# A change to a kernel

A Trainium2 kernel in raw Bass. Each change is traced through the code before it is run; then its result is given, and at the end why.

## The inputs

From the reference program:

~~~python
D_MODEL = 1024
BATCH = 1
SEQ = 512
DEPTH = 1
MEM_LEN = 256
ATT_W = D_MODEL // 2
ATT_HD = 64
ATT_HEADS = ATT_W // ATT_HD
DILATED = ((128, 1), (512, 4), (2048, 16))
BLK = 128
ML_W = D_MODEL // 2
ML_HEADS = 4
ML_HD = ML_W // ML_HEADS
CHUNK = 128
CONV_K = 4
MIX_W = ATT_W + ML_W
SPLITS = [ATT_W, 2 * ATT_W, 3 * ATT_W, 3 * ATT_W + 2 * ML_W, 3 * ATT_W + 3 * ML_W, 3 * ATT_W + 4 * ML_W]
W_IN = 3 * ATT_W + 4 * ML_W + 2 * ML_HEADS
XA_HEADS = 4
XA_HD = D_MODEL // XA_HEADS
D_FF = ((8 * D_MODEL // 3 + 255) // 256) * 256
REL_BUCKETS = 32
REL_MAX_DIST = 2048
ALPHA = (2 * DEPTH) ** 0.25
BETA = (8 * DEPTH) ** -0.25
LN_EPS = 1e-5
NEG = -1e30
kernel_name = 'hymba_dilated_mlstm_macaron_deepnorm'
_drawn_inputs = setup_inputs
def setup_inputs(seed: int = 0) -> dict:
    key = jax.random.key(seed)
    ks = jax.random.split(key, 20)
    f32 = jnp.float32
    nrm = lambda k, shape, scale: jax.random.normal(k, shape, f32) * scale
    return {
        'x': nrm(ks[0], (BATCH, SEQ, D_MODEL), 1.0),
        'mem': nrm(ks[1], (BATCH, MEM_LEN, D_MODEL), 1.0),
        'rel_bias': nrm(ks[2], (REL_BUCKETS, ATT_HEADS), 0.1),
        'ln_g': 1.0 + nrm(ks[3], (DEPTH, 4, D_MODEL), 0.02),
        'ln_b': nrm(ks[4], (DEPTH, 4, D_MODEL), 0.02),
        'ffn_w_gate': nrm(ks[5], (DEPTH, 2, D_MODEL, D_FF), D_MODEL ** -0.5),
        'ffn_w_up': nrm(ks[6], (DEPTH, 2, D_MODEL, D_FF), D_MODEL ** -0.5),
        'ffn_w_down': nrm(ks[7], (DEPTH, 2, D_FF, D_MODEL), BETA * D_FF ** -0.5),
        'w_in': nrm(ks[8], (DEPTH, D_MODEL, W_IN), D_MODEL ** -0.5),
        'conv_w': nrm(ks[9], (DEPTH, CONV_K, 2 * ML_W), CONV_K ** -0.5),
        'conv_b': nrm(ks[10], (DEPTH, 2 * ML_W), 0.02),
        'ig_bias': nrm(ks[11], (DEPTH, ML_HEADS), 0.1),
        'fg_bias': jnp.linspace(3.0, 6.0, ML_HEADS, dtype=f32)[None] + nrm(ks[12], (DEPTH, ML_HEADS), 0.1),
        'ml_norm_g': 1.0 + nrm(ks[13], (DEPTH, ML_W), 0.02),
        'w_out': nrm(ks[14], (DEPTH, MIX_W, D_MODEL), BETA * MIX_W ** -0.5),
        'xq_w': nrm(ks[15], (DEPTH, D_MODEL, D_MODEL), D_MODEL ** -0.5),
        'xkv_w': nrm(ks[16], (DEPTH, D_MODEL, 2 * D_MODEL), D_MODEL ** -0.5),
        'xo_w': nrm(ks[17], (DEPTH, D_MODEL, D_MODEL), BETA * D_MODEL ** -0.5),
    }
def setup_inputs(seed=0):
    import zlib
    import numpy as np
    out = dict(_drawn_inputs(seed))
    spreads = {}
    factors = {'rel_bias': 8.0, 'conv_b': 8.0, 'ig_bias': 8.0, 'ml_norm_g': 8.0}
    for name, (base, spread) in spreads.items():
        noise = np.random.default_rng([zlib.crc32(name.encode()), seed]).standard_normal(out[name].shape)
        drawn = base * np.exp(spread * noise) if base else spread * noise
        out[name] = __import__('jax').numpy.asarray(drawn.astype(out[name].dtype))
    for name, factor in factors.items():
        out[name] = (out[name] * factor).astype(out[name].dtype)
    return out
~~~

## The kernel

This version passes the check below. Parts that the changes do not touch are left out, as marked.

~~~python
import math
from contextlib import ExitStack
import concourse.bass as bass
from concourse import mybir
F32 = mybir.dt.float32
F32R = mybir.dt.float32r
ALU = mybir.AluOpType
ACT = mybir.ActivationFunctionType
AXX = mybir.AxisListType.X
P = 128
LN_EPS = 1e-5
MAX_F32 = 3.4e38
ALPHA = 2 ** 0.25
RAW = 3
SPL = 6
# ... lines 16 to 24 left out
        self.eng, self.sem, self.base, self.k = eng, sem, 0, 0
# ... lines 26 to 37 left out
def macaron_layer(nc, x, mem_cols, ln_g, ln_b, units, gate_cols, ig_bias, fg_bias, ml_g,
                  bias_by_key, lnm, conv_cols, g_rows, out):
    S, D = x.shape[1], x.shape[2]
    KT = D // P
    NB = S // P
    MB = mem_cols.shape[2] // P
# ... lines 44 to 56 left out
    assert (S, D, MB, MW // MH, KT, HD, CK) == (512, 1024, 2, P, 8, 64, 4)
# ... lines 58 to 66 left out
    U_XK = U_C2 + 4
    U_WO = U_XK + KT
# ... lines 69 to 90 left out
    with ctx:
        KB = 1024
# ... lines 93 to 96 left out
        def at(name, shape, offset, dt=F32):
            return nc.alloc_sbuf_tensor_at(name, shape, dt, offset=offset)
# ... lines 99 to 107 left out
        whi = [sb(f"whi{s}", [P, D], F32R) for s in range(SPL)]
        wlo = [sb(f"wlo{s}", [P, D], F32R) for s in range(SPL)]
# ... lines 110 to 135 left out
        hs_at = cursor[0]
        ar_at = hs_at + 24 * KB
        hhi = [at(f"hhi{s}", [P, S], hs_at + s * 4 * KB, F32R) for s in range(SPL)]
        hlo = [at(f"hlo{s}", [P, S], hs_at + s * 4 * KB + 2 * KB, F32R) for s in range(SPL)]
        wg_raw = at("wg_raw", [P, KT, GW], hs_at + 12 * KB)
        vs = [at(f"vs{j}", [P, AH, 2 * HD], (hs_at if j < 2 else ar_at) + 4 * j * KB, F32R) for j in range(NB)]
        memn = at("memn", [P, KT, MB * P], hs_at)
        gsp = at("gsp", [P, MH, S], hs_at + 8 * KB)
        gdiag = at("gdiag", [P, MH * NB, P], hs_at + 16 * KB)
        wb = [at(f"wb{s}", [P, S], hs_at + (8 + 2 * s) * KB) for s in range(2)]
        lg = [at(f"lg{s}", [P, S], hs_at + (18 + 2 * s) * KB) for s in range(3)]
        cursor[0] += 24 * KB
        ar = cursor[0]
        assert ar == ar_at
        XTF = [0, ar + 121 * KB // 2]
        xth = [at("xth0", [P, KT, S], ar, F32R), at("xth1", [P, KT, S], ar + 32 * KB, F32R),
               at("xth2", [P, KT, S], ar, F32R), at("xth3", [P, KT, S], XTF[1], F32R)]
        xtl = [at("xtl0", [P, KT, S], ar + 16 * KB, F32R), at("xtl1", [P, KT, S], ar + 48 * KB, F32R),
               at("xtl2", [P, KT, S], ar + 16 * KB, F32R), at("xtl3", [P, KT, S], XTF[1] + 16 * KB, F32R)]
        hb = [at("h0", [P, FT * S], ar + 32 * KB), at("h1", [P, FT * S], ar)]
        eg = [[at(f"eg0_{s}", [P, S], ar + (76 + 2 * s) * KB) for s in range(3)],
              [at(f"eg1_{s}", [P, S], ar + (44 + 2 * s) * KB) for s in range(3)]]
        mt = [None, at("mt1", [P, KT * S], ar), at("mt2", [P, KT * S], ar + 32 * KB)]
        r_ig, r_f, r_a = (at(f"gate_row{s}", [MH, S], ar + (2 + 2 * s) * KB) for s in range(3))
        r_e, r_one, r_sum = (at(f"gate_row{s}", [MH, S], hs_at + (12 + 2 * s) * KB) for s in range(3, 6))
        qk = [at(f"qk{s}", [P, S], ar + (16 + 2 * s) * KB) for s in range(4)]
        heads_at = [[ar + (24 + 2 * t) * KB for t in range(4)] + [ar + 78 * KB, ar + 80 * KB],
                    [ar + (16 + 2 * t) * KB for t in range(4)] + [hs_at + 12 * KB, hs_at + 14 * KB]]
# ... lines 164 to 169 stand in the diff
        pal = at("pal", [P, 3 * P], ar + 64 * KB + 1536, F32R)
        pbh = at("pbh", [P, NB, 2 * P], ar + 67 * KB, F32R)
        pbl = at("pbl", [P, NB, 2 * P], ar + 71 * KB, F32R)
        ob = [at(f"ob{s}", [P, NB, P], ar + (74 + 2 * s if s < 2 else 52 + 2 * s) * KB) for s in range(MH)]
        ew = [at(f"ew{s}", [P, S], ar + (78 + 2 * s) * KB) for s in range(2)]
        vx = at("vx", [P, NB, MH, P + 1], ar + 82 * KB)
        grow = at("grow", [MH, S], ar + 82 * KB + NB * MH * (P + 1) * 4)
        wg = at("wg", [P, KT, 64 + GW], ar + 82 * KB, F32R)
        mth = at("mth", [P, KT, MB * P], ar + 32 * KB, F32R)
        mtl = at("mtl", [P, KT, MB * P], ar + 40 * KB, F32R)
        km = at("km", [P, KT, MB * P], ar + 48 * KB)
        kmh = at("kmh", [P, KT, MB * P], gb_at, F32R)
        kml = at("kml", [P, KT, MB * P], ar + 48 * KB, F32R)
        xph = [at(f"xph{s}", [P, MB, S], ar + (56 + 4 * s) * KB, F32R) for s in range(2)]
        xpl = [at(f"xpl{s}", [P, MB, S], ar + (67 + 21 * s) * KB, F32R) for s in range(2)]
        xp = [at(f"xp{s}", [P, MB * P], ar + (64 + s) * KB) for s in range(3)]
        vmh = at("vmh", [P, MB, D], ar + 72 * KB, F32R)
        vml = at("vml", [P, MB, D], hs_at + 16 * KB, F32R)
        qxh = [at(f"qxh{s}", [P, S], ar + (80 + 2 * s) * KB, F32R) for s in range(4)]
        qxl = [at(f"qxl{s}", [P, S], ar + (40 + 2 * s) * KB, F32R) for s in range(4)]
        squares = [at(f"squares{n}", [P, D], ar + (64 if n < 2 else 32) * KB) for n in range(4)]
        centered = [at(f"centered{n}", [P, D], ar + (68 if n < 2 else 36) * KB) for n in range(4)]
        cursor[0] += 185 * KB // 2
        assert cursor[0] <= start + size, (cursor[0], start + size)
        ps = [ctx.enter_context(nc.psum_tensor(f"ps{b}", [P, 512], F32)) for b in range(8)]
        def sem(name):
            return ctx.enter_context(nc.semaphore(name))
# ... lines 197 to 209 left out
        unit_used = sem("unit_used")
# ... lines 211 to 244 left out
        tr_done = sem("tr_done")
        p_scaled = sem("p_scaled")
        p_hi_done = sem("p_hi_done")
        p_lo_done = sem("p_lo_done")
        v_lo_done = sem("v_lo_done")
        pv_done = sem("pv_done")
        part_done = sem("part_done")
        att_out = sem("att_out")
        ot_done = sem("ot_done")
        mt_ev = sem("mt_ev")
        conv_y = sem("conv_y")
        conv_tanh_done = sem("conv_tanh_done")
        conv_out = sem("conv_out")
        om_done = sem("om_done")
# ... lines 259 to 264 stand in the diff
        hvar_done = sem("hvar_done")
        hr_done = sem("hr_done")
        hn_done = sem("hn_done")
        mhi_done = sem("mhi_done")
        mlo_done = sem("mlo_done")
        xv_ev = sem("xv_ev")
        xv_lo_done = sem("xv_lo_done")
        xt_lo_done = sem("xt_lo_done")
        xk_ev = sem("xk_ev")
        xk_hi_done = sem("xk_hi_done")
        xk_lo_done = sem("xk_lo_done")
        xq_lo_done = sem("xq_lo_done")
        xq_ev = sem("xq_ev")
        xl_ready = sem("xl_ready")
        xm_done = sem("xm_done")
        xe_done = sem("xe_done")
        xp_done = sem("xp_done")
        xt_done = sem("xt_done")
        xt_ev = sem("xt_ev")
        xo_ready = sem("xo_ready")
        a_step = sem("a_step")
        v_step = sem("v_step")
        def transposed(n):
            i = n % NB
            p = ps[2 + n % 2][:, 0:(i + 1) * P]
            return p if i < 2 else p.rearrange("p (j c) -> p j c", c=P)
# ... lines 291 to 296 left out
        def _(sp):
# ... lines 298 to 307 left out
            for b in range(NB):
                for h in range(2):
                    c = slice(h * 512, h * 512 + 512)
# ... lines 311 to 314 left out
        def _(pool):
# ... lines 316 to 334 left out
            pool.wait_ge(unit_used, U_VA)
            pool.wait_ge(pool_ok, 2)
            for s in range(2):
                for e in range(2):
                    other = slice(HD - e * HD, P - e * HD)
# ... lines 340 to 345 left out
            def bias_masked(h):
                pool.wait_ge(wb_in[h % 2], 16 * (h // 2 + 1))
                nc.gpsimd.tensor_tensor(wb[h % 2][:, :], wb[h % 2][:, :], lnm_sb[:, :], ALU.add).then_inc(wb_ready, 1)
# ... lines 349 to 353 left out
            nc.gpsimd.memset(vx[:, :, :, :], 1.0).then_inc(pool_ok, 1)
            pool.wait_ge(rows_done, 1)
            pool.dma_start(g_rows, grow[:, :]).then_inc(g_out, 16)
            for h in range(2, AH):
                bias_in(h)
                bias_masked(h)
            pool.wait_ge(g_out, 16)
            pool.wait_ge(lg_done, NA)
            pool.dma_start(gsp[:, :, :], g_rows.partition_broadcast(P)).then_inc(gsp_in, 16)
            pool.wait_ge(gsp_in, 16)
            pool.wait_ge(tr_done, NA)
            nc.gpsimd.affine_select(out=gdiag[:, :, :], in_=gsp[:, :, :].rearrange("p h (b c) -> p (h b) c", b=NB),
                                    compare_op=ALU.is_ge, fill=1e30, base=0, pattern=[[0, MH * NB], [1, P]],
# ... lines 367 to 372 stand in the diff
            load_gb(2)
            pool.wait_ge(ln_done, NB * 3)
            load_gb(3)
        @block.tensor
        def _(pe):
            mm = nc.tensor.matmul
            def need(u, i=None):
                pe.wait_ge(lo_done, lin(u + 1, SPL, i))
            def three(dst, lh, ll, rh, rl, start, stop):
                mm(dst, lh, rh, start=start, stop=False)
                mm(dst, lh, rl, start=False, stop=False)
                return mm(dst, ll, rh, start=False, stop=stop)
            def cols_part(u, dst, xh, xl, k0, k1, rows=slice(None), used=True):
                s = u % SPL
                for k in range(k0, k1):
                    last = three(dst, whi[s][:, k * P:(k + 1) * P], wlo[s][:, k * P:(k + 1) * P],
                                 xh[:, k, rows], xl[:, k, rows], k == 0, k == KT - 1)
                if k1 == KT and used:
                    last.then_inc(unit_used, 1)
# ... lines 392 to 397 left out
            def ffn_up(n):
                u0, xh, xl = U_FFN[n], xth[3 * n], xtl[3 * n]
                def tile(f, i=None):
# ... lines 401 to 404 left out
                    cols_part(u0 + 2 * f, ps[bank][:, :], xh, xl, 0, KT)
                    need(u0 + 2 * f + 1, i)
                    cols_part(u0 + 2 * f + 1, ps[bank + 1][:, :], xh, xl, 0, KT)
                if n == 0:
                    cols = [slice(u * P, (u + 1) * P) for u in range(4)]
                    pe.wait_ge(first_hi_done, 1)
                    pe.wait_ge(xhi_done, 1)
                    for u in range(4):
                        mm(ps[u][:, :], whi[0][:, cols[u]], xh[:, 0, :], start=True, stop=False)
                    pe.wait_ge(first_lo_done, 1)
                    for u in range(4):
                        mm(ps[u][:, :], whi[0][:, cols[u]], xl[:, 0, :], start=False, stop=False)
                    need(0)
                    for u in range(4):
                        last = mm(ps[u][:, :], wlo[0][:, cols[u]], xh[:, 0, :], start=False, stop=False)
                    last.then_inc(unit_used, 1)
                    for k in range(1, KT):
                        need(k)
                        for u in range(4):
                            cols = slice(u * P, (u + 1) * P)
                            last = three(ps[u][:, :], whi[k % SPL][:, cols], wlo[k % SPL][:, cols],
                                         xh[:, k, :], xl[:, k, :], False, k == KT - 1)
                        last.then_inc(unit_used, 1)
                else:
                    pe.wait_ge(xlo_done, NB * 2 + 2)
                    for u in range(3):
                        need(u0 + u)
                        cols_part(u0 + u, ps[u][:, 0:256], xh, xl, 0, KT, slice(0, 256), False)
# ... lines 433 to 436 left out
                    for u in range(3):
                        cols_part(u0 + u, ps[u][:, 256:512], xh, xl, 0, KT, slice(256, 512))
                    need(u0 + 3)
                    cols_part(u0 + 3, ps[3][:, :], xh, xl, 0, KT)
# ... lines 441 to 445 left out
            def product(n, k, b, start, stop, halves=(0, 1)):
                u0, nk, h0 = DOWN[n]
                u, s = u0 + k, (h0 + k) % SPL
                for half in halves:
                    c = slice(half * 512, half * 512 + 512)
                    last = three(ps[2 * b + half][:, :], hhi[s][:, b * P:(b + 1) * P],
                                 hlo[s][:, b * P:(b + 1) * P], whi[u % SPL][:, c], wlo[u % SPL][:, c],
# ... lines 453 to 457 left out
            def open_block(n, b, k0=0, k1=TAIL, used=False):
                for k in range(k0, k1):
# ... lines 460 to 462 left out
                    if used:
                        last.then_inc(unit_used, 1)
            def down(n, order, first):
                nk = DOWN[n][1]
                def k_tile(k, i=None):
# ... lines 468 to 473 left out
                    last.then_inc(unit_used, 1)
# ... lines 475 to 484 left out
                for b in range(NB):
                    for half in range(2):
                        end = b == NB - 1 and half == 1
                        for k in range(nk - TAIL, nk):
                            if b == 0 and half == 0:
                                need_both(n, k)
                            last = product(n, k, b, False, k == nk - 1, (half,))
                            if end:
                                last.then_inc(unit_used, 1)
# ... lines 494 to 497 left out
            def rows_block(u0, b, dst, xh, xl):
                for t in range(4):
# ... lines 500 to 502 left out
                    for kk in range(2):
                        k = 2 * t + kk
                        last = three(dst, xh[:, k, b * P:(b + 1) * P], xl[:, k, b * P:(b + 1) * P],
                                     whi[s][:, kk * 512:(kk + 1) * 512], wlo[s][:, kk * 512:(kk + 1) * 512],
                                     k == 0, k == KT - 1)
                    if b == NB - 1:
                        last.then_inc(unit_used, 1)
                if b < NB - 1:
                    last.then_inc(grp_done, 1)
            def warm(count):
                for _ in range(count):
                    mm(ps[7][:, 0:P], ident[:, :], ident[:, :], start=True, stop=True)
# ... lines 515 to 525 left out
            for k in range(KT):
                mm(ps[1][0:64 + GW, :], wg[:, k, :], xh[:, k, :], start=k == 0, stop=False)
                last = mm(ps[1][0:64 + GW, :], wg[:, k, :], xl[:, k, :], start=False, stop=k == KT - 1)
# ... lines 529 to 538 left out
            def project(u, g, k0=0, k1=KT):
# ... lines 540 to 542 left out
                cols_part(u, ps[6 + g % 2][:, :], xh, xl, k0, k1)
# ... lines 544 to 552 left out
            def logits(n):
# ... lines 554 to 566 left out
                mm(ps[n % 2][:, 0:w], q, kh[p % 2][e][:, 0:w], start=True, stop=False)
                mm(ps[n % 2][:, 0:w], q, kl[p % 2][e][:, 0:w], start=False, stop=True).then_inc(lg_ready, 1)
# ... lines 569 to 576 left out
            def values(h, part):
# ... lines 578 to 584 left out
                for j in range(i0 + 2):
                    i = max(i0, j)
                    dst = ps[4 + h % 2][:, i * P:(i0 + 2) * P]
                    for high, p in ((True, (pah, pbh)[part]), (False, (pal, pbl)[part])):
# ... lines 589 to 592 left out
                        last = mm(dst, vs[j][:, h, :], probs, start=high and j == 0, stop=not high and j == i0 + 1)
# ... lines 594 to 617 left out
                if n + LEAD < NA:
                    project(U_QK + 2 + t, G_QK + 2 + t, 2 * k, 2 * k + 2)
                else:
                    rows_group(U_VM, G_VM, n + LEAD - NA)
            for b in range(LEAD, NB):
                attention(NA + b - LEAD)
                rows_group(U_VM, G_VM, b)
            attention(NA + 2)
            def kq(h, j):
                s = NB * h + j
                if j == 0:
                    pe.wait_ge(conv_out, 2 * h + 2)
                if s < 2:
# ... lines 631 to 638 stand in the diff
                    pe.wait_ge(pool_ok, 3)
                    pe.wait_ge(att_out, AH)
                else:
                    pe.wait_ge(fin1_done, h)
                for i in range(NB):
                    c = 256 * (i % 2)
                    pe.wait_ge(st_done, NB * h + i + 1)
                    for j in range(i + 1):
                        slot = (NA + NB * h + j) % PTS
                        last = mm(ps[4 + i // 2][:, c:c + P + 1], pt[slot][:, (i - j) * P:(i - j + 1) * P],
                                  vx[:, j, h, :], start=j == 0, stop=j == i)
                last.then_inc(mpv_done, 1)
            def mem_key(t):
                if t == 0:
                    pe.wait_ge(pj_ev, evacuated(G_C2 + 3))
                elif t >= 2:
                    pe.wait_ge(xk_ev, t - 1)
                need(U_XK + t)
                for half in range(2):
                    if t == 0:
                        pe.wait_ge(mlo_done, half + 1)
                    cols_part(U_XK + t, ps[6 + t % 2][:, 0:MB * P], mth, mtl, 4 * half, 4 * half + 4)
            for h in range(MH):
                kq(h, 0)
                kq(h, 1)
                if h == 0:
                    project(U_C1, G_C1)
                elif h == 1:
                    project(U_C2, G_C2)
                elif h == 3:
                    mem_key(2)
                kq(h, 2)
                kq(h, 3)
                if h == 0:
                    project(U_C1 + 1, G_C1 + 1)
                    rows_group(U_OM, G_OM, 0)
                elif h == 1:
                    project(U_C2 + 1, G_C2 + 1)
# ... lines 677 to 692 left out
            def first(b):
                if b == 3:
                    pe.wait_ge(xk_ev, KT)
# ... lines 696 to 704 left out
            for k in range(KT):
# ... lines 706 to 709 left out
                for b in range(MB):
                    for half in range(2):
                        c = slice(half * 512, half * 512 + 512)
                        last = three(ps[2 * b + half][:, :], mth[:, k, b * P:(b + 1) * P],
                                     mtl[:, k, b * P:(b + 1) * P], whi[u % SPL][:, c], wlo[u % SPL][:, c],
                                     k == 0, k == KT - 1)
                last.then_inc(unit_used, 1)
            def query(t, k0=0, k1=KT):
# ... lines 718 to 721 left out
                cols_part(U_XQ + t, ps[6 + t % 2][:, :], xth[2], xtl[2], k0, k1)
# ... lines 723 to 725 left out
            for n in range(NX + 4):
                if 2 <= n < NX + 2:
# ... lines 728 to 731 left out
                    for b in range(MB):
# ... lines 733 to 743 left out
                if n < NX:
# ... lines 745 to 749 left out
                    if n == 0:
                        pe.wait_ge(xv_lo_done, 2 * MB)
                    if n >= 2:
                        pe.wait_ge(xe_done, n - 1)
                    for c in range(2):
                        s, rows = (2 * h + c) % 4, slice(i * P, (i + 1) * P)
                        last = three(ps[n % 2][:, 0:MB * P], qxh[s][:, rows], qxl[s][:, rows],
                                     kmh[:, 2 * h + c, :], kml[:, 2 * h + c, :], c == 0, c == 1)
                    last.then_inc(xl_ready, 1)
                if n >= 6 and (n - 6) % NB < 2:
# ... lines 760 to 764 left out
                    for b in range(MB):
                        cols = slice((2 * h + c) * P, (2 * h + c + 1) * P)
                        last = three(ps[4 + c][:, :], vmh[:, b, cols], vml[:, b, cols],
                                     xph[h % 2][:, b, :], xpl[h % 2][:, b, :], b == 0, b == MB - 1)
# ... lines 769 to 787 left out
        def _(act):
            step = Steps(act, a_step)
            def fn(*a, **k):
                return nc.scalar.activation(*a, **k)
            def split(c, i=None):
# ... lines 793 to 795 left out
                if i is not None or c >= SPL:
                    act.wait_ge(unit_used, lin(c - SPL + 1, SPL, i))
                fn(whi[c % SPL][:, :], raw[c % RAW][:, :], ACT.Copy).then_inc(hi_done, 1)
            def split_act(n, k, src, i=None):
                u0, nk, h0 = DOWN[n]
                if i is not None or k >= SPL:
                    act.wait_ge(unit_used, lin(u0 + k - SPL + 1, SPL, i))
                fn(hhi[(h0 + k) % SPL][:, :], src, ACT.Copy).then_inc(hhi_done, 1)
            def x_hi(n, b):
                act.wait_ge(xtr_done, NB * (n - 1) + b + 1)
                for h in range(2):
                    fn(xth[n][:, 4 * h:4 * h + 4, b * P:(b + 1) * P],
                       ps[2 * b + h][:, :].rearrange("p (k c) -> p k c", k=4), ACT.Copy).then_inc(xhi_done, 1)
            def inv_std(n, b):
                act.wait_ge(mean_done, NB * n + b + 1)
                step.link(fn(squares[n][:, :], xn[:, b, :], ACT.Square, bias=nmean[:, b:b + 1],
                             accum_out=sqsum[:, b:b + 1]))
                step.link(fn(rstd[:, b:b + 1], sqsum[:, b:b + 1], ACT.Ln, scale=1.0 / D, bias=eps_col[:, 0:1]))
                fn(rstd[:, b:b + 1], rstd[:, b:b + 1], ACT.Exp, scale=-0.5).then_inc(rstd_done, 1)
# ... lines 815 to 827 left out
            def ffn_up(n):
                u0 = U_FFN[n]
                act.preload_act_table_set("exp_and_others")
                def tile(f, i=None):
                    split(u0 + 2 * f + AHEAD, i)
                    act.wait_ge(unit_used, lin(u0 + 2 * f + 1, SPL, i) if n or f >= 2 or i is not None else KT)
                    if i is not None or n or f >= 3:
                        act.wait_ge(h_done, lin(FT * n + f - 2, 3, i))
                    fn(eg[n][f % 3][:, :], ps[2 * (f % 3)][:, :], ACT.Tanh, scale=0.5).then_inc(eg_ready, 1)
# ... lines 837 to 839 left out
                if n == 0:
                    act.wait_ge(small_in, 16 * SMALL)
                    act.wait_ge(pool_ok, 2)
                    fn(wg[:, :, 0:GW], wg_raw[:, :, :], ACT.Copy).then_inc(wg_hi_done, 1)
# ... lines 844 to 882 left out
            def split_opening(k):
                act.wait_ge(raw_in[k % RAW], 16 * (k // RAW + 1))
                fn(xth[0][:, k, :], raw[k % RAW][:, 0:S], ACT.Copy).then_inc(xhi_done, 1)
                if k == 0:
                    return
                if k >= SPL:
                    act.wait_ge(unit_used, k - SPL + 1)
                fn(whi[k % SPL][:, 0:512], raw[k % RAW][:, S:], ACT.Copy).then_inc(hi_done, 1)
# ... lines 891 to 894 left out
            def evacuate(g, dst, ready, value, func=ACT.Copy, scale=1.0, bank=None):
# ... lines 896 to 899 left out
                fn(dst, src, func, scale=scale).then_inc(pj_ev, 1)
            def va_block(b):
                ready = (grp_done, b + 1) if b < 3 else (unit_used, U_VA + 4)
# ... lines 903 to 913 left out
            fn(r_f[:, :], ps[1][32:GW, :], ACT.Copy).then_inc(f_ready, 1)
            fn(r_e[:, :], ps[1][96:64 + GW, :], ACT.Copy).then_inc(f_ready, 1)
            fn(r_a[:, :], ps[1][64:64 + MH, :], ACT.Copy).then_inc(f_ready, 1)
            def half(e):
                return slice(e * HD, e * HD + HD)
            def q_hi(p):
                act.wait_ge(unit_used, U_QK + 2 * p + 1)
                for e in range(2):
                    fn(qs[p % 2][e][half(e), :], ps[6 + G_QK % 2][half(e), :], ACT.Copy, scale=HD ** -0.5)\
                        .then_inc(head_hi_done, 1)
            def k_hi(p, e):
                act.wait_ge(unit_used, U_QK + 2 * p + 2)
                for d in (e, 1 - e):
                    fn(kh[p % 2][e][half(d), :], ps[7 - G_QK % 2][half(e), :], ACT.Copy).then_inc(head_hi_done, 1)
            def conv_tile(t):
                if t >= 2:
                    act.wait_ge(conv_out, t - 1)
                evacuate(G_CONV[t], craw[t % 2][:, CK - 1:], unit_used, U_CONV[t] + 1)
            def conv_tanh(t):
                act.wait_ge(conv_y, t + 1)
                fn(craw[t % 2][:, CK - 1:], cy[t % 2][:, :], ACT.Tanh, scale=0.5).then_inc(conv_tanh_done, 1)
# ... lines 935 to 937 left out
            step.link(fn(r_e[:, :], r_e[:, :], ACT.Exp, scale=-1.0))
            fn(r_e[:, :], r_e[:, :], ACT.Ln, bias=1.0).then_inc(flog_done, 1)
# ... lines 940 to 942 left out
            def exp_min():
                act.wait_ge(gcol_ready, 1)
                act.wait_ge(acol_done, 1)
                fn(emin[:, :, :], ps[5][:, 16:32].rearrange("p (b c) -> p b c", b=NB), ACT.Exp)\
                    .then_inc(emin_done, 1)
            def probs(n):
                w = (n % NB + 1) * P
                act.wait_ge(lg_done, n + 1)
                fn(lg[n % 3][:, 0:w], lg[n % 3][:, 0:w], ACT.Exp, bias=nmax[:, n:n + 1], scale=-1.0,
                   accum_out=rsum[:, n:n + 1]).then_inc(p_done, 1)
            def p_hi(n):
# ... lines 954 to 957 left out
                fn(prob_blocks(pah, pbh, i), transposed(n), ACT.Copy).then_inc(p_hi_done, 1)
            def part_copy(h):
                t, e = divmod(h, 2)
                act.wait_ge(pv_done, 2 * h + 2)
                fn(mt[1][half(e), t * S:(t + 1) * S], ps[4 + h % 2][half(1 - e), :], ACT.Copy).then_inc(part_done, 1)
            def mt_copy(h):
                act.wait_ge(ot_done, h + 1)
                t = PAIRS + h
                fn(mt[1][:, t * S:(t + 1) * S], ps[3][:, :], ACT.Copy).then_inc(mt_ev, 1)
# ... lines 967 to 986 left out
            def vm_block(b):
                ready = (grp_done, 3 + b + 1) if b < 3 else (unit_used, U_VM + 4)
                evacuate(G_VM + b, vx[:, b, :, 0:P], *ready)
            def om_block(b):
                ready = (grp_done, 6 + b + 1) if b < 3 else (unit_used, U_OM + 4)
# ... lines 992 to 1004 left out
            def weights(h, j):
# ... lines 1006 to 1010 left out
                if s >= 2:
                    act.wait_ge(st_done, s - 1)
                last = fn(ew[j % 2][:, 0:P], gdiag[:, s, :], ACT.Exp, scale=-1.0, bias=acol[:, j, h:h + 1])
                if j < NB - 1:
                    last = fn(ew[j % 2][:, P:S - j * P], gsp[:, h, (j + 1) * P:S], ACT.Exp, scale=-1.0,
                              bias=acol[:, j, h:h + 1])
                last.then_inc(e_done, 1)
            def head_std(h0, h1):
                act.wait_ge(hvar_done, h1)
                step.link(fn(hrs[:, h0:h1, :], hmv[:, h0:h1, :, 1], ACT.Ln, bias=eps_col[:, 0:1]))
                fn(hrs[:, h0:h1, :], hrs[:, h0:h1, :], ACT.Exp, scale=-0.5).then_inc(hr_done, 1)
            def mem_hi(b):
                act.wait_ge(mem_in, 16)
                fn(mth[:, 4 * b:4 * b + 4, :], memn[:, 4 * b:4 * b + 4, :], ACT.Copy).then_inc(mhi_done, 1)
# ... lines 1025 to 1030 stand in the diff
            split(U_C1 + AHEAD)
            conv_tile(2)
            weights(0, 2)
            weights(0, 3)
            split(U_C1 + 1 + AHEAD)
            conv_tile(3)
            conv_tanh(2)
            om_block(0)
            split(U_OM + 4)
# ... lines 1040 to 1045 stand in the diff
            om_block(3)
            weights(1, 0)
            weights(1, 1)
            split(U_C2 + AHEAD)
            conv_tile(4)
            weights(1, 2)
            weights(1, 3)
            split(U_C2 + 1 + AHEAD)
            conv_tanh(4)
# ... lines 1055 to 1060 stand in the diff
            weights(2, 1)
            conv_tile(7)
            weights(2, 2)
            weights(2, 3)
            conv_tanh(6)
            mem_hi(0)
            mem_hi(1)
            conv_tanh(7)
            weights(3, 0)
            weights(3, 1)
            for t in range(2):
                split(U_XK + t + AHEAD)
                key_tile(t)
            weights(3, 2)
            weights(3, 3)
            split(U_XK + 2 + AHEAD)
            key_tile(2)
            act.preload_act_table_set("natural_log_exp_and_others")
            head_std(0, MH - 1)
            for t in range(3, 5):
                split(U_XK + t + AHEAD)
                key_tile(t)
            split_mt(1, 0)
            split_mt(1, 1)
            for h in range(MH - 1):
                split(U_XK + 5 + h + AHEAD)
                key_tile(5 + h)
                mt_copy(h)
                if h < 2:
                    split_mt(1, 2 + h)
            head_std(MH - 1, MH)
            mt_copy(MH - 1)
            mt_down(1)
            def key_hi(half):
                act.wait_ge(xk_ev, KT)
                act.wait_ge(ln_done, NB * 2)
                rows = slice(4 * half, 4 * half + 4)
                fn(kmh[:, rows, :], km[:, rows, :], ACT.Copy).then_inc(xk_hi_done, 1)
            for k in range(KT):
                split(U_XV + k + AHEAD)
                if k == 4:
                    x_hi(2, 3)
                elif k >= 6:
                    key_hi(k - 6)
            act.wait_ge(unit_used, U_XV + KT)
            for b in range(MB):
                for h in range(2):
                    fn(vmh[:, b, h * 512:(h + 1) * 512], ps[2 * b + h][:, :], ACT.Copy).then_inc(xv_ev, 1)
            def query(t):
                act.wait_ge(unit_used, U_XQ + t + 1)
                fn(qxh[t % 4][:, :], ps[6 + t % 2][:, :], ACT.Copy, scale=XSCALE).then_inc(xq_ev, 1)
# ... lines 1112 to 1115 left out
            for n in range(NX + 5):
                if n % 2 == 0 and 2 <= n <= 12:
                    query(1 + n // 2)
                if 2 <= n < NX + 2:
# ... lines 1120 to 1123 left out
                    fn(xph[h % 2][:, :, i * P:(i + 1) * P],
                       ps[2 + n % 2][:, 0:MB * P].rearrange("p (b c) -> p b c", b=MB), ACT.Copy).then_inc(xt_ev, 1)
                if n < NX:
# ... lines 1127 to 1129 left out
                    fn(xp[n % 3][:, :], ps[n % 2][:, 0:MB * P], ACT.Exp, bias=nmax[:, n:n + 1],
# ... lines 1131 to 1133 left out
                if n >= 7 and (n - 7) % NB < 2:
# ... lines 1135 to 1137 left out
                    fn(mt[2][:, t * S:(t + 1) * S], ps[4 + c][:, :], ACT.Copy).then_inc(mt_ev, 1)
# ... lines 1139 to 1145 left out
        def _(dve):
            v = nc.vector
            step = Steps(dve, v_step)
            def split(c, i=None):
# ... lines 1150 to 1152 left out
                v.tensor_tensor(wlo[c % SPL][:, :], raw[c % RAW][:, :], whi[c % SPL][:, :].bitcast(F32),
                                ALU.subtract).then_inc(lo_done, 1)
            def split_act(n, k, src, i=None):
# ... lines 1156 to 1158 left out
                v.tensor_tensor(hlo[s][:, :], src, hhi[s][:, :].bitcast(F32), ALU.subtract).then_inc(hlo_done, 1)
            def x_lo(n, b):
                for h in range(2):
                    dve.wait_ge(xhi_done, KT + 2 * (NB * (n - 1) + b) + h + 1)
                    blk = (slice(None), slice(4 * h, 4 * h + 4), slice(b * P, (b + 1) * P))
                    last = v.tensor_tensor(xtl[n][blk], ps[2 * b + h][:, :].rearrange("p (k c) -> p k c", k=4),
                                           xth[n][blk].bitcast(F32), ALU.subtract)
                last.then_inc(xlo_done, 1)
            def norm(n, b):
                for h in range(2):
                    if b < NB - 1 or h == 0:
                        dve.wait_ge(acc_done, (2 * NB - 1) * n + 2 * b + h + 1)
                    else:
                        dve.wait_ge(unit_used, DOWN[n][0] + DOWN[n][1])
                    if n == 0 and h == 0:
                        dve.wait_ge(x_in[b], 16)
                    half = xn[:, b, h * 512:(h + 1) * 512]
                    step.inc(v.scalar_tensor_tensor(out=half, in0=half, scalar=ALPHA, in1=ps[2 * b + h][:, :],
                                                    op0=ALU.mult, op1=ALU.add, accum_out=xsum[:, b, h:h + 1]))
                dve.wait_ge(v_step, step.base + step.k)
                v.tensor_scalar(nmean[:, b:b + 1], xsum[:, b, 0:1], xsum[:, b, 1:2], -1.0 / D, ALU.add, ALU.mult)\
# ... lines 1180 to 1182 left out
                step.link(v.scalar_tensor_tensor(out=centered[n][:, :], in0=xn[:, b, :], scalar=nmean[:, b:b + 1],
                                                 in1=gb[:, 0, :], op0=ALU.add, op1=ALU.mult))
                dve.wait_ge(rstd_done, NB * n + b + 1)
                if n < 3:
                    v.scalar_tensor_tensor(out=xn[:, b, :], in0=centered[n][:, :], scalar=rstd[:, b:b + 1],
                                           in1=gb[:, 1, :], op0=ALU.mult, op1=ALU.add).then_inc(ln_done, 1)
                else:
                    for h in range(2):
                        c = slice(h * 512, h * 512 + 512)
                        v.scalar_tensor_tensor(out=xn[:, b, c], in0=centered[n][:, c], scalar=rstd[:, b:b + 1],
                                               in1=gb[:, 1, c], op0=ALU.mult, op1=ALU.add).then_inc(out_ready, 1)
# ... lines 1194 to 1198 left out
            def ffn_up(n):
                u0 = U_FFN[n]
                def tile(f, i=None):
# ... lines 1202 to 1205 left out
                    step.link(v.scalar_tensor_tensor(out=e[:, :], in0=e[:, :], scalar=1.0, in1=ps[bank][:, :],
                                                     op0=ALU.add, op1=ALU.mult))
                    dve.wait_ge(unit_used, lin(u0 + 2 * f + 2, SPL, i) if n or f or i is not None else KT)
# ... lines 1209 to 1213 left out
                if n == 0:
                    dve.wait_ge(wg_hi_done, 1)
                    v.tensor_tensor(wg[:, :, 64:], wg_raw[:, :, :], wg[:, :, 0:GW].bitcast(F32), ALU.subtract)\
# ... lines 1217 to 1259 left out
            v.tensor_copy(whi[0][:, 0:512], raw[0][:, S:]).then_inc(first_hi_done, 1)
            for k in range(KT):
                dve.wait_ge(xhi_done, k + 1)
                last = v.tensor_tensor(xtl[0][:, k, :], raw[k % RAW][:, 0:S], xth[0][:, k, :].bitcast(F32), ALU.subtract)
# ... lines 1264 to 1269 left out
                v.tensor_tensor(wlo[k % SPL][:, 0:512], raw[k % RAW][:, S:], whi[k % SPL][:, 0:512].bitcast(F32),
                                ALU.subtract).then_inc(lo_done, 1)
            ffn_up(0)
            ffn_down(0)
            def v_lo(b):
                dve.wait_ge(pj_ev, b + 1)
                src = ps[2 * b][:, :].rearrange("p (h c) -> p h c", h=AH)
                v.tensor_tensor(vs[b][:, :, HD:], src, vs[b][:, :, 0:HD].bitcast(F32), ALU.subtract)\
# ... lines 1278 to 1287 left out
            def half(e):
                return slice(e * HD, e * HD + HD)
            def q_lo(p, e):
                dve.wait_ge(head_hi_done, 6 * p + 1 + e)
                v.scalar_tensor_tensor(out=qs[p % 2][e][half(1 - e), :], in0=ps[6 + G_QK % 2][half(e), :],
                                       scalar=HD ** -0.5, in1=qs[p % 2][e][half(e), :].bitcast(F32),
                                       op0=ALU.mult, op1=ALU.subtract).then_inc(head_lo_done, 1)
            def k_lo(p, e):
                dve.wait_ge(head_hi_done, 6 * p + 4 + 2 * e)
                v.tensor_tensor(kl[p % 2][e][half(e), :], ps[7 - G_QK % 2][half(e), :],
                                kh[p % 2][e][half(e), :].bitcast(F32), ALU.subtract).then_inc(head_lo_done, 1)
# ... lines 1299 to 1303 left out
            step.link(v.scalar_tensor_tensor(out=r_f[:, :], in0=r_f[:, :], scalar=gbias[:, 1:2], in1=r_e[:, :],
                                             op0=ALU.add, op1=ALU.add))
# ... lines 1306 to 1308 left out
            v.scalar_tensor_tensor(out=r_ig[:, :], in0=ps[1][0:MH, :], scalar=gbias[:, 0:1], in1=r_a[:, :],
                                   op0=ALU.add, op1=ALU.add).then_inc(ig_done, 1)
# ... lines 1311 to 1313 left out
            step.link(v.scalar_tensor_tensor(out=r_f[:, :], in0=r_f[:, :], scalar=0.0, in1=r_e[:, :],
                                             op0=ALU.min, op1=ALU.subtract))
            step.link(v.tensor_tensor_scan(r_sum[:, :], r_one[:, :], r_f[:, :], 0.0, ALU.mult, ALU.add))
            dve.wait_ge(ig_done, 1)
            step.link(v.tensor_tensor(r_a[:, :], r_ig[:, :], r_sum[:, :], ALU.subtract))
            step.link(v.tensor_tensor_scan(grow[:, :], r_a[:, :], r_a[:, :], 0.0, ALU.max, ALU.max))
            v.scalar_tensor_tensor(out=r_f[:, :], in0=r_sum[:, :], scalar=-1.0, in1=grow[:, :],
                                   op0=ALU.mult, op1=ALU.subtract).then_inc(rows_done, 1)
            k_lo(0, 0)
            k_lo(0, 1)
            def logits(n):
# ... lines 1325 to 1331 left out
                v.tensor_tensor_reduce(out=lg[n % 3][:, 0:w], in0=ps[n % 2][:, 0:w], in1=wb[h % 2][:, S - w:S],
                                       scale=-1.0, scalar=MAX_F32, op0=ALU.add, op1=ALU.min,
# ... lines 1334 to 1340 left out
            def p_lo(n):
                dve.wait_ge(p_hi_done, n + 1)
                v.tensor_tensor(prob_blocks(pal, pbl, n % NB), transposed(n),
                                prob_blocks(pah, pbh, n % NB).bitcast(F32), ALU.subtract).then_inc(p_lo_done, 1)
            def add_part(h):
                t, e = divmod(h, 2)
                dve.wait_ge(part_done, h + 1)
                o = mt[1][half(e), t * S:(t + 1) * S]
                v.tensor_tensor(o, ps[4 + h % 2][half(e), :], o, ALU.add).then_inc(att_out, 1)
            def conv(t):
# ... lines 1351 to 1353 left out
                step.link(v.tensor_scalar(y[:, :], r[:, 0:S], ccol[:, c:c + 1],
                                          ccol[:, CK * KT + c:CK * KT + c + 1], ALU.mult, ALU.add))
                for j in range(1, CK):
                    last = v.scalar_tensor_tensor(out=y[:, :], in0=r[:, j:j + S], scalar=ccol[:, KT * j + c:KT * j + c + 1],
                                                  in1=y[:, :], op0=ALU.mult, op1=ALU.add)
# ... lines 1359 to 1361 left out
            def silu(t):
                y, e = cy[t % 2], craw[t % 2][:, CK - 1:]
                dve.wait_ge(conv_tanh_done, t + 1)
                if t >= 4:
                    dve.wait_ge(kq_done, NB * (t // 2 - 1))
                v.scalar_tensor_tensor(out=qk[t % 4][:, :], in0=e, scalar=1.0, in1=y[:, :],
                                       op0=ALU.add, op1=ALU.mult).then_inc(conv_out, 1)
# ... lines 1369 to 1399 left out
            def sigmoid_om(b):
                dve.wait_ge(pj_ev, evacuated(G_OM + b))
                v.tensor_scalar(om[:, b, :], om[:, b, :], 1.0, 0.5, ALU.add, ALU.mult).then_inc(om_done, 1)
            def weigh(h, j):
                s = NB * h + j
                w = S - j * P
                dve.wait_ge(kq_done, s + 1)
# ... lines 1407 to 1413 left out
            def gated(h):
# ... lines 1415 to 1418 left out
                if h >= 2:
                    dve.wait_ge(unit_used, U_XK)
# ... lines 1421 to 1447 left out
            def head_norm(h):
# ... lines 1449 to 1451 left out
                for i in range(NB):
                    step.inc(v.tensor_scalar(o[:, i, :], o[:, i, :], hmv[:, h, i, 0:1], hrs[:, h, i:i + 1],
                                             ALU.subtract, ALU.mult))
# ... lines 1455 to 1457 left out
            def mem_lo(b):
                dve.wait_ge(mhi_done, b + 1)
                rows = slice(4 * b, 4 * b + 4)
                v.tensor_tensor(mtl[:, rows, :], memn[:, rows, :], mth[:, rows, :].bitcast(F32), ALU.subtract)\
                    .then_inc(mlo_done, 1)
# ... lines 1463 to 1505 left out
            split(U_XK + AHEAD)
            split(U_XK + 1 + AHEAD)
            weigh(3, 0)
            weigh(3, 1)
            gated(2)
            weigh(3, 2)
            weigh(3, 3)
            split(U_XK + 2 + AHEAD)
            for h in range(MH - 1):
                head_norm(h)
                if h < 2:
                    split(U_XK + 3 + h + AHEAD)
            gated(MH - 1)
            split_mt(1, 0)
            split_mt(1, 1)
            for h in range(MH - 1):
                split(U_XK + 5 + h + AHEAD)
                if h < 2:
                    split_mt(1, 2 + h)
            head_norm(MH - 1)
            mt_down(1)
            def key_lo(half):
                dve.wait_ge(xk_hi_done, half + 1)
                rows = slice(4 * half, 4 * half + 4)
                v.tensor_tensor(kml[:, rows, :], km[:, rows, :], kmh[:, rows, :].bitcast(F32), ALU.subtract)\
                    .then_inc(xk_lo_done, 1)
            def query_lo(t):
                dve.wait_ge(xq_ev, t + 1)
                v.scalar_tensor_tensor(out=qxl[t % 4][:, :], in0=ps[6 + t % 2][:, :], scalar=XSCALE,
                                       in1=qxh[t % 4][:, :].bitcast(F32), op0=ALU.mult, op1=ALU.subtract)\
                    .then_inc(xq_lo_done, 1)
            for k in range(KT):
                split(U_XV + k + AHEAD)
                if k == 4:
                    x_lo(2, 3)
                elif k >= 6:
                    key_lo(k - 6)
            for b in range(MB):
                for h in range(2):
                    dve.wait_ge(xv_ev, 2 * b + h + 1)
                    c = slice(h * 512, (h + 1) * 512)
                    v.tensor_tensor(vml[:, b, c], ps[2 * b + h][:, :], vmh[:, b, c].bitcast(F32), ALU.subtract)\
# ... lines 1548 to 1552 left out
            def xp_lo(m):
                h, i = divmod(m, NB)
                dve.wait_ge(xt_ev, m + 1)
                blk = (slice(None), slice(None), slice(i * P, (i + 1) * P))
                v.tensor_tensor(xpl[h % 2][blk], ps[2 + m % 2][:, 0:MB * P].rearrange("p (b c) -> p b c", b=MB),
                                xph[h % 2][blk].bitcast(F32), ALU.subtract).then_inc(xt_lo_done, 1)
            def row_max(n):
                dve.wait_ge(xl_ready, n + 1)
                v.tensor_reduce(nmax[:, n:n + 1], ps[n % 2][:, 0:MB * P], AXX, ALU.max, negate=True)\
# ... lines 1562 to 1598 left out
def kernel(**inputs):
# ... lines 1600 to 1615 left out
    def rows(m):
        return [m[k * P:(k + 1) * P, :] for k in range(m.shape[0] // P)]
    def ffn(n, first):
        g, u, d = a['ffn_w_gate'][0, n], a['ffn_w_up'][0, n], a['ffn_w_down'][0, n]
        return [cols(m, f) for f in range(first, g.shape[1] // P) for m in (g, u)] + rows(d)
# ... lines 1621 to 1630 left out
    units += [cols(xkv, t) for t in range(dim // P)] + rows(a['w_out'][0]) + rows(xkv[:, dim:])
    units += [cols(a['xq_w'][0], t) for t in range(dim // P)] + rows(a['xo_w'][0]) + ffn(1, 0)
# ... lines 1633 to 1652 left out
~~~

## The check

Each version is built for the chip and then run in the instruction-level simulator with its race detector on. The run must end, and the outputs must be finite and agree with the reference within bounds. A version can fail by a data race, a semaphore race, a deadlock, NaN or inf, wrong values, a read of memory that it has not written, or a refusal by the build. The simulator fills memory that was never written with NaN and refuses most reads of bytes that still belong to an earlier tile. The race detector takes semaphore waits and drains, with what follows from them, as order. Queue order serves between TensorE's matmuls and transposes, except in the row-tile case below; on another engine it does not order a compute instruction's write after an earlier compute instruction's read, whatever the distance. It also counts as data races, when nothing orders them, two engines on one PSUM bank and 32-partition quadrant, reads included; two matmuls from different row tiles of one tiling mode into one bank and quadrant; and two Pool instructions in which different Q7 cores both read or both write the same 16 partitions, the cores being counted from each operand's start partition. A wait on an engine's compute instruction covers its earlier compute instructions. Most reads of SBUF or PSUM bytes last written under another tensor's name are refused, padding included.

## Change 1, to the kernel above

~~~diff
--- before.py
+++ after.py
@@ -164,6 +164,8 @@
         qs = [[at(f"qs{s}_{e}", [P, S], heads_at[s][e], F32R) for e in range(2)] for s in range(2)]
         kh = [[at(f"kh{s}_{e}", [P, S], heads_at[s][2 + e], F32R) for e in range(2)] for s in range(2)]
         kl = [[at(f"kl{s}_{e}", [P, S], heads_at[s][4 + e], F32R) for e in range(2)] for s in range(2)]
+        qkh = [at(f"qkh{t}", [P, S], hs_at + (8 + 2 * t) * KB, F32R) for t in range(4)]
+        qkl = [at(f"qkl{t}", [P, S], hs_at + (16 + 2 * t) * KB, F32R) for t in range(4)]
         om = at("om", [P, NB, MW], ar + 24 * KB)
         pt = [at(f"pt{s}", [P, S], ar + (64 + 2 * s) * KB) for s in range(PTS)]
         pah = at("pah", [P, 3 * P], ar + 64 * KB, F32R)
@@ -259,6 +261,8 @@
         gdiag_done = sem("gdiag_done")
         e_done = sem("e_done")
         kq_done = sem("kq_done")
+        qk_hi_done = sem("qk_hi_done")
+        qk_lo_done = sem("qk_lo_done")
         st_done = sem("st_done")
         mpv_done = sem("mpv_done")
         fin1_done = sem("fin1_done")
@@ -367,6 +371,10 @@
                                     channel_multiplier=-1).then_inc(gdiag_done, 1)
             pool.wait_ge(pv_done, 2 * AH)
             pool.dma_start(memn[:, :, :], mem_cols).then_inc(mem_in, 16)
+            for t in range(2, 6):
+                pool.wait_ge(qk_hi_done, t - 1)
+                nc.gpsimd.tensor_tensor(qkl[t - 2][:, :], qk[t % 4][:, :], qkh[t - 2][:, :].bitcast(F32), ALU.subtract)\
+                    .then_inc(qk_lo_done, 1)
             pool.wait_ge(conv_out, 2 * MH)
             load_gb(1)
             pool.wait_ge(xl_ready, NX)
@@ -631,8 +639,15 @@
                     pe.wait_ge(lg_done, NA)
                 else:
                     pe.wait_ge(st_done, s - 1)
-                mm(ps[j % 2][:, 0:S - j * P], qk[(2 * h + 1) % 4][:, j * P:(j + 1) * P],
-                   qk[(2 * h) % 4][:, j * P:S], start=True, stop=True).then_inc(kq_done, 1)
+                keys, rows = slice(j * P, (j + 1) * P), slice(j * P, S)
+                if h in (1, 2) and j < NB - 1:
+                    q, k = 2 * h - 2, 2 * h - 1
+                    pe.wait_ge(qk_lo_done, 2 * h)
+                    three(ps[j % 2][:, 0:S - j * P], qkh[k][:, keys], qkl[k][:, keys],
+                          qkh[q][:, rows], qkl[q][:, rows], True, True).then_inc(kq_done, 1)
+                else:
+                    mm(ps[j % 2][:, 0:S - j * P], qk[(2 * h + 1) % 4][:, keys],
+                       qk[(2 * h) % 4][:, rows], start=True, stop=True).then_inc(kq_done, 1)
             def numerators(h):
                 if h == 0:
                     pe.wait_ge(pj_ev, evacuated(G_VM + NB - 1))
@@ -1025,6 +1040,9 @@
             def key_tile(t):
                 act.wait_ge(unit_used, U_XK + t + 1)
                 fn(km[:, t, :], ps[6 + t % 2][:, 0:MB * P], ACT.Copy).then_inc(xk_ev, 1)
+            def qk_hi(t):
+                act.wait_ge(conv_out, t + 1)
+                fn(qkh[t - 2][:, :], qk[t % 4][:, :], ACT.Copy).then_inc(qk_hi_done, 1)
             weights(0, 0)
             weights(0, 1)
             part_copy(AH - 1)
@@ -1040,6 +1058,8 @@
             conv_tanh(3)
             om_block(1)
             split(U_OM + 5)
+            qk_hi(2)
+            qk_hi(3)
             om_block(2)
             split(U_OM + 6)
             split(U_OM + 7)
@@ -1055,6 +1075,8 @@
             conv_tile(5)
             conv_tanh(5)
             split(U_C2 + 2 + AHEAD)
+            qk_hi(4)
+            qk_hi(5)
             conv_tile(6)
             split(U_C2 + 3 + AHEAD)
             weights(2, 0)
~~~

### Trace

1. The diff hunk by hunk.
- Tensors: `qkh{0..3}` at hs_at + 8, 10, 12, 14 KB and `qkl{0..3}` at hs_at + 16, 18, 20, 22 KB, each [128, 512] F32R, 2 KB per partition.
- Semaphores: `qk_hi_done` and `qk_lo_done`.
- Pool: after the `memn` DMA, four subtracts for t = 2..5 read `qk[t % 4]` and `qkh[t-2]` and write `qkl[t-2]`.
- PE: `kq` for h = 1, 2 and j < 3 waits `qk_lo_done` >= 2h and runs `three` into `ps[j % 2]`.
- ACT: `qk_hi(t)` waits `conv_out` >= t+1 and writes `qkh[t-2]`. Calls 2 and 3 follow `split(U_OM + 5)`. Calls 4 and 5 follow `split(U_C2 + 2 + AHEAD)`.

2. Are the operands legal? The ACT copy goes SBUF to SBUF with F32R output, the form used for `kmh`. The Pool subtract has three SBUF operands, so no PSUM is touched by Pool. All operands start at partition 0 and span 128, so each Q7 core handles its own 16 partitions. `three` receives four F32R operands with 128 stationary columns. The widths are 512, 384 and 256, within one 2 KB bank. The last block (j = 3) keeps the plain fp32 matmul. Nothing here would be refused.

3. Do the indices pair correctly? In the plain form, h = 1 uses `qk[3]` as key and `qk[2]` as query. The new form has q = 0 and k = 1, which come from t = 2 and t = 3, that is `qk[2]` and `qk[3]`. For h = 2, q = 2 and k = 3 come from t = 4 and 5, that is `qk[0]` and `qk[1]`. The plain form gives `qk[5 % 4]` = `qk[1]` and `qk[4 % 4]` = `qk[0]`, so they agree. The counts agree too: `qk_lo_done` >= 2 needs t = 2, 3, and >= 4 needs t = 4, 5.

4. Can the new waits lock up? `qk_hi(2)` needs `conv_out` 3, which comes from `silu(2)` after `conv_tanh(2)`, already issued on ACT. `qk_hi(3)` needs `conv_tanh(3)`, also issued before. `qk_hi(4)` and `qk_hi(5)` need `silu(4)` and `silu(5)`. These wait `kq_done` >= 4, which is head 0's products alone. Pool waits `pv_done` 16 and then `qk_hi_done` 1..4. Its next wait, `conv_out` 8, lies behind those. PE at `kq(1, 0)` needs `qk_lo_done` 2, and `qk_hi(3)` on ACT comes before `om_block(2)`. No cycle shows in the printed lines. The DVE order in the omitted lines cannot be followed.

5. Is `qk` overwritten under the new readers? `silu(6)` writes `qk[2]` after `kq_done` >= 8. That covers `kq(1, 3)`, and PE had waited `qk_lo_done` >= 2 before `kq(1, 0)`. Pool's reads of `qk[2]` and `qk[3]` are thus covered, and the ACT reads too through `qk_hi_done`. This source hazard is closed by `pe.wait_ge(qk_lo_done, 2 * h)`.

6. What else lives at the chosen addresses?
- `memn` is 8·256·4 = 8 KB at hs_at + 0..8, clear of the new names.
- `gsp` is [128, 4, 512] fp32 at hs_at + 8, so head h occupies 8 + 2h to 10 + 2h KB. This is exactly `qkh[h]`.
- `gdiag` is [128, 16, 128] fp32 at hs_at + 16. Head h covers s = 4h..4h+3, four blocks of 512 B, so 16 + 2h to 18 + 2h KB. This is exactly `qkl[h]`.
So tile t = 2 takes head 0's gate data, t = 3 head 1's, t = 4 head 2's and t = 5 head 3's. The question is whether each head's gate data is dead when it is taken.

7. Head 0, for `qkh[0]` and `qkl[0]`. The readers are `weights(0, 0)` to `weights(0, 3)`, all before `conv_tanh(2)` on ACT. `conv_out` 3 comes from `silu(2)`, which waits `conv_tanh_done` 3. That wait covers the earlier ACT instructions. `qk_hi(2)` is therefore ordered after those reads, and Pool's `qkl[0]` follows through `qk_hi_done` 1. `affine_select` had read `gsp` on Pool, and `weights` can use `gdiag` only after it. Head 0 is dead in the printed ACT order.

8. Head 1, for `qkh[1]` and `qkl[1]`. The ACT order is `qk_hi(2)`, `qk_hi(3)`, `om_block(2)`, two splits, `om_block(3)`, and only then `weights(1, 0)`. That call reads `gdiag[:, 4, :]` at hs_at + 18 KB, then `gsp[:, 1, 128:512]` at hs_at + 10.5 KB. `qk_hi(3)` has already written hs_at + 10..12 KB. Pool's t = 3 subtract waits only `qk_hi_done` >= 2 and writes hs_at + 18..20 KB.

9. Does anything order Pool's write of `qkl[1]` against ACT's read of `gdiag[:, 4, :]`? With s = 4, ACT waits `st_done` >= 3, which DVE raises at `weigh(0, 2)`. That depends on head 0's `kq` and weights, none of which waits `qk_lo_done`. The only printed waiter on `qk_lo_done` is PE from `kq(1, 0)` onward. Its product feeds `weigh(1, 0)`, `st_done` 5, which is later than the wait at s = 4. Lines 1006 to 1010 are left out, but the hunks show no edit inside `weights`, so they cannot name the new semaphore. In the other direction, Pool's write depends on `qk_hi(3)`, which precedes the read in ACT order and says nothing of its completion. The pair is unordered both ways.

10. Would the bytes be wrong even apart from that? Yes. `gsp` head 1 is overwritten by ACT itself before it is read, so on every schedule `weights(1, 0)` meets bytes last written as `qkh1`. The `gdiag` read comes first in the call, and most likely Pool's subtract has finished by then: one [128, 512] operation against two splits and two om evacuations. The same pattern repeats for t = 4 and t = 5 against `weights(2, ...)` and `weights(3, ...)`, since `qk_hi(4)` and `qk_hi(5)` precede both.

11. Weighing. Indices, waits for `qk` and operand rules hold. The placement is off by one head: operands for head h are laid over gate data of a later or equal head that is still to be read. The earliest meeting is `weights(1, 0)`, whose first instruction reads `gdiag` block 4 with nothing ordering it against Pool's `qkl[1]` write, a race on every schedule. The next instruction reads `gsp` bytes owned by `qkh1`, which would be refused as another tensor's data, and wrong decay weights would follow. The forecast is a data race, with the stale-name read as the close second.

Verdict before the run: it fails with a data race (chance of passing: 3 in 100).

### Result

The version read memory that it had not written, or went out of bounds.

~~~text
RuntimeError: Attempt to read data for sbuf tensor gdiag_108 (id: 66) accessed memory that's potentially conflicting with
  - qkl1_159 (line 98, 
~~~

## Trying a fix

Steps 8 to 10 found it: `gdiag_108` is read by `weights(1, 0)`, `qkl1_159` owns the bytes; the message is cut. Head 1 needs bytes outside live gate data: `vs2`/`vs3`'s space, idle until `mt_copy`. Head 2, colliding likewise, fits gate heads 0 and 1, dead by then.

~~~diff
--- before.py
+++ after.py
@@ -165,6 +165,6 @@
         kh = [[at(f"kh{s}_{e}", [P, S], heads_at[s][2 + e], F32R) for e in range(2)] for s in range(2)]
         kl = [[at(f"kl{s}_{e}", [P, S], heads_at[s][4 + e], F32R) for e in range(2)] for s in range(2)]
-        qkh = [at(f"qkh{t}", [P, S], hs_at + (8 + 2 * t) * KB, F32R) for t in range(4)]
-        qkl = [at(f"qkl{t}", [P, S], hs_at + (16 + 2 * t) * KB, F32R) for t in range(4)]
+        qkh = [at(f"qkh{t}", [P, S], (ar + 8 * KB if t < 2 else hs_at + 4 * KB) + 2 * t * KB, F32R) for t in range(4)]
+        qkl = [at(f"qkl{t}", [P, S], (ar if t < 2 else hs_at) + (12 + 2 * t) * KB, F32R) for t in range(4)]
         om = at("om", [P, NB, MW], ar + 24 * KB)
         pt = [at(f"pt{s}", [P, S], ar + (64 + 2 * s) * KB) for s in range(PTS)]
~~~

At ar + 8 to 16 KB, `pv_done` 16 retires the `vs` reads before either writer; `mt_copy(0)` comes after head 1's products. Head 2's tiles take hs_at + 8 to 12 and 16 to 20 KB; `conv_out` 5 follows `conv_tanh(4)`, hence `weights(1, 3)`. No space is added. The remaining risk is the unprinted DVE order: if `silu(5)` stands behind `conv(6)`, `qk_hi(5)` blocks `conv_tile(6)` and deadlocks. A pass is likelier. Chance of passing: 84 in 100.

The patched version passed the check.

The run confirms that the gate data of heads 1 to 3 is intact when read, and that neither `vs` nor `mt1` conflicts with the new places. The patched version was not run on a chip. The patch cures the fault and keeps the whole split; it adds no wait. The deadlock risk in the forecast was a guess at the left-out DVE order, and the run did not bear it out.

## Why change 1 failed

The deciding rule is the check's: most reads of bytes last written under another tensor's name are refused. Before the change, no printed line wrote over `gsp` or `gdiag` between their filling on Pool and the last `weights` call.

A chip would be harmed, by the code: ACT itself overwrites head 1's part of `gsp` with `qkh[1]` before `weights(1, 0)` reads it, and head 1's decay weights are then computed from key values (not run).

The trace in hindsight. Steps 6, 8 and 10 reached the real cause. Step 11 went wrong in ranking it: it put "a race on every schedule" above "the close second", the stale-name read. It gave the refusal only to the next instruction's `gsp` read, while the message refuses the `gdiag` read itself. Step 10 had already said that Pool's subtract had most likely finished before ACT read block 4, and the check states that most such reads are refused. The read of the overwritten `gsp` was moreover certain whatever Pool did, since both the writer and the reader are ACT's own.

Step 11 also misstates the placement: "a later or equal head" does not hold for t = 2, a head 1 operand that lies over head 0's gate data, which step 7 had found dead.

The race of step 9 fits the printed waits, though lines 677 to 692 and 1006 to 1010 are left out, and the message does not report it. The patched version has neither fault, since head 1's operands no longer touch the gate data and head 2's lie over the parts of heads 0 and 1, written once those are dead.

To carry over. When new tensors are laid over a buffer that is consumed piece by piece, check for each piece that waits order its last read before the write that takes its bytes. If the write lands before a remaining read, the refusal of another tensor's bytes can be what is reported, as here, even where the pair is also unordered.
